# A change to a kernel

A Trainium2 kernel in raw Bass. Each change is traced through the code before it is run; then its result is given, and at the end why.

## The inputs

From the reference program:

~~~python
D_MODEL = 1024
BATCH = 1
SEQ = 256
DEPTH = 1
DEC_BATCH = 8
DEC_SEQ = 8
PAST_LEN = 2048
PAGE_SIZE = 128
HEAD_DIM = 64
MIX_WIDTH = D_MODEL
CONV_CH = MIX_WIDTH // 4
CONV_K = 31
NSA_HEADS = MIX_WIDTH // 2 // HEAD_DIM
NSA_KV_HEADS = max(1, NSA_HEADS // 4)
GQA_GROUP = NSA_HEADS // NSA_KV_HEADS
CMP_BLOCK = 64
SEL_BLOCK = 64
N_SEL = 16
WINDOW = 512
Q_BLOCK = 64
FORCE_SCORE = 1e4
RET_HEADS = MIX_WIDTH // 4 // HEAD_DIM
RET_CHUNK = 128
N_EXPERTS = 32
TOP_K = 4
D_FF = D_MODEL
SWIGLU_LIMIT = 7.0
SWIGLU_ALPHA = 1.702
MOE_BLOCK = 128
PLE_DIM = 256
DEEPNORM_ALPHA = (2 * DEPTH) ** 0.25
DEEPNORM_BETA = (8 * DEPTH) ** -0.25
LN_EPS = 1e-5
NEG_INF = -1e30
TINY = 1e-30
COL_CONV = 2 * CONV_CH
COL_Q = NSA_HEADS * HEAD_DIM
COL_KV = 6 * NSA_KV_HEADS * HEAD_DIM
COL_GATE = 3 * NSA_HEADS
COL_RET = 4 * RET_HEADS * HEAD_DIM
IN_COLS = COL_CONV + COL_Q + COL_KV + COL_GATE + COL_RET
kernel_name = 'hybrid_conv_nsa_retention_moe_decoder_step'
~~~

The reference program's inputs, by name, type and shape:

~~~text
x_prompt: float32 [1, 256, 1024]
x_sample: float32 [8, 8, 1024]
p_prompt: float32 [1, 1, 256, 256]
p_sample: float32 [1, 8, 8, 256]
cache_nsa_kv: float32 [1, 160, 128, 4, 2, 64]
cache_win_kv: float32 [1, 8, 512, 2, 2, 64]
state_ret: float32 [1, 8, 4, 64, 64]
state_conv: float32 [1, 8, 30, 256]
page_table: int32 [8, 16]
w_in: float32 [1, 1024, 2840]
w_out: float32 [1, 1024, 1024]
conv_w: float32 [1, 31, 256]
conv_b: float32 [1, 256]
conv_ln_g: float32 [1, 256]
conv_ln_b: float32 [1, 256]
ret_norm_g: float32 [1, 256]
ln1_g: float32 [1, 1024]
ln1_b: float32 [1, 1024]
w_router: float32 [1, 1024, 32]
b_router: float32 [1, 32]
w_up: float32 [1, 32, 1024, 2048]
b_up: float32 [1, 32, 2048]
w_down: float32 [1, 32, 1024, 1024]
b_down: float32 [1, 32, 1024]
w_ple: float32 [1, 256, 1024]
w_plg: float32 [1, 1024, 1024]
ln2_g: float32 [1, 1024]
ln2_b: float32 [1, 1024]
~~~

## The kernel

This version passes the check below. Parts that the changes do not touch are left out, as marked.

~~~python
import math
F = 4
D, NPR, NB, TS = 1024, 256, 8, 8
NSM = NB * TS
NT = NPR + NSM
KT = D // 128
HD, HEADS, KV, GQ = 64, 8, 2, 4
PAST, PAGE = 2048, 128
NPG = PAST // PAGE
WIN = 512
RH, CC, CK = 4, 256, 31
NE, TOPK, FF, PLE = 32, 4, 1024, 256
CAP = 128
ROUNDS = -(-NT // CAP)
ENTRY = 16
HALF = CAP // 2
ALPHA = 2 ** 0.25
EPS, TINY, NEG = 1e-5, 1e-30, -1e30
LIMIT, SALPHA = 7.0, 1.702
MT = [128, 128, 64]
TQ, TCK, TSK, TWK, TRQ, TRK, TA, TG, TCV, TSV, TWV, TGATE, TRV, TRG = 0, 4, 5, 6, 7, 9, 11, 13, 15, 16, 17, 18, 19, 21
NTILE = 23
def const_layout():
# ... lines 24 to 28 left out
    for group in (sizes, late):
        at = 0
# ... lines 31 to 35 left out
def constants():
# ... lines 37 to 57 left out
    ds = q[None, :] - q[:, None]
# ... lines 59 to 126 left out
def build(nc, A, O):
# ... lines 128 to 132 left out
    MUL, ADD, SUB, MAXOP = ALU.mult, ALU.add, ALU.subtract, ALU.max
    JOB = jobs()
    LAY, NCONST, NLATE, LATE = const_layout()
    TE, VE, SE, GE = nc.tensor, nc.vector, nc.scalar, nc.gpsimd
    ctx = ExitStack()
    with ctx:
        def sem(name):
            return ctx.enter_context(nc.semaphore(name))
        def many(name, n):
            return [sem(f"{name}{k}") for k in range(n)]
        SLOT = 2048
        YCOLS = 2 * D + 3 * 128
        SIZE = 52960 - 8 * SLOT - YCOLS
        with nc.sbuf_tensor("early", [128, 8 * SLOT], f32) as early_part, nc.sbuf_tensor("early_rows", [128, YCOLS], f32) as early_rows:
            pass
        w_hi = ctx.enter_context(nc.sbuf_tensor("w_hi", [128, 3, SLOT], f32r))
        w_lo = ctx.enter_context(nc.sbuf_tensor("w_lo", [128, 3, SLOT], f32r))
        x_split = ctx.enter_context(nc.sbuf_tensor("x_split", [128, 4, 8 * CAP], f32r))
        y_part = ctx.enter_context(nc.sbuf_tensor("y_part", [128, YCOLS], f32))
        arena = ctx.enter_context(nc.sbuf_tensor("arena", [128, SIZE], f32))
        page_ids = ctx.enter_context(nc.sbuf_tensor("page_ids", [1, NB * NPG], i32))
# ... lines 154 to 156 left out
        h_dram = nc.dram_tensor("h_dram", [NT, D], f32).ap()
        slot_dram = nc.dram_tensor("slot_dram", [CAP * ROUNDS * NE, ENTRY], i32).ap()
        y_dram = nc.dram_tensor("y_dram", [NT * TOPK, D], f32).ap()
        conv_w = ctx.enter_context(nc.sbuf_tensor("conv_w", [128, 2, CK + 1], f32))
        psum = ctx.enter_context(nc.psum_tensor("psum", [128, 8, 512], f32))
# ... lines 162 to 167 left out
        class Cut:
            def __init__(self, at, end, of=None):
                self.at, self.end, self.of = at, end, arena if of is None else of
            def take(self, *dims):
                a = self.of[:, self.at:self.at + math.prod(dims)]
                self.at += math.prod(dims)
                assert self.at <= self.end, (dims, self.at, self.end)
                return split(a, dims)
# ... lines 176 to 185 left out
        w_out = Cut(0, U0).take(KT, D)
        w_plg = Cut(0, 4 * SLOT, early_part).take(KT, D)
        w_ple = Cut(4 * SLOT, 5 * SLOT, early_part).take(2, D)
# ... lines 189 to 197 left out
        ident, ones = const("ident"), const("ones")
# ... lines 199 to 209 left out
        assert xc.at <= X0 + 3072 + 4096
        xc.at = X0 + 3072 + 4096
# ... lines 212 to 224 left out
        mx, nmx, sums, fac = sm.take(4), sm.take(4), sm.take(4), sm.take(4)
# ... lines 226 to 236 left out
        assert ru.at <= C0 - NPR and su.at <= C0 - NPR
        acc = Cut(U0, C0).take(3, D)
        h = Cut(U0 + 3 * D, C0).take(3, D)
        ln = Cut(R0, M0).take(2, D)
        ec = Cut(X0, SIZE)
        wr, br, pT = ec.take(KT, NE), ec.take(NE), ec.take(2, NT)
        bup = ec.take(NE, 16)
        NI = ROUNDS * NE
        Mk, G = ec.take(3, NE), ec.take(3, NE)
        lg, top8, idxf, neg_top = ec.take(NE), ec.take(3, 8), ec.take(3, TOPK), ec.take(3)
        g4, gsum = ec.take(3, TOPK), ec.take(3)
# ... lines 248 to 254 stand in the diff
        gg, uu = ec.take(8, CAP), ec.take(8, CAP)
        onehot, weighted = split(gg.rearrange("p a b -> p (a b)")[:, 0:3 * TOPK * NE], (3, TOPK, NE)), \
            split(uu.rearrange("p a b -> p (a b)")[:, 0:3 * TOPK * NE], (3, TOPK, NE))
        act_sb = Cut(U0 + 6 * D, C0).take(8, CAP)
        xg = ec.take(D)
        slots = ec.take(NI, ENTRY).bitcast(i32)
        entries = ec.take(3, TOPK, ENTRY).bitcast(i32)
        chunk_in = [arena[:, k * SLOT:(k + 1) * SLOT] for k in range(4)] + [arena[:, R0:R0 + SLOT], arena[:, M0:M0 + SLOT]]
        assert SLOT <= KT * NT and SLOT == 2 * D
        many_i = page_ids
# ... lines 265 to 271 stand in the diff
        const_in, late_in, x_in, ids_in = sem("const_in"), sem("late_in"), sem("x_in"), sem("ids_in")
        w_in_here, cmp_here, sel_here = many("w_in_here", 4), many("cmp_here", 2), many("sel_here", NB)
        batch_means = sem("batch_means")
        conv_in, vec_in, wout_in, plg_in, ple_in = sem("conv_in"), sem("vec_in"), sem("wout_in"), sem("plg_in"), sem("ple_in")
        sin_in, xrow_in, ln1_in, ln2_in, moe_in = sem("sin_in"), sem("xrow_in"), sem("ln1_in"), sem("ln2_in"), sem("moe_in")
        vnew_in = sem("vnew_in")
        conv_e, conv_ready = sem("conv_e"), sem("conv_ready")
        gsig_ready, qbd_ready = sem("gsig_ready"), sem("qbd_ready")
        means_ready, cmp_max, cmp_exp, pcm_ready = sem("means_ready"), sem("cmp_max"), sem("cmp_exp"), sem("pcm_ready")
        pgc_ready = sem("pgc_ready")
        s_max, s_exp, s_fac, s_scaled = sem("s_max"), sem("s_exp"), sem("s_fac"), sem("s_scaled")
        pmean_ready, pc_max, pc_exp, pc_ready = sem("pmean_ready"), sem("pc_max"), sem("pc_exp"), sem("pc_ready")
        p_max, p_exp, p_fac, p_scaled = sem("p_max"), sem("p_exp"), sem("p_fac"), sem("p_scaled")
        kd_ready, qd_ready, rets_ready = sem("kd_ready"), sem("qd_ready"), sem("rets_ready")
        ret_e, ret_done, convn_in, conv_sig, mix_ready = sem("ret_e"), sem("ret_done"), sem("convn_in"), sem("conv_sig"), sem("mix_ready")
        states_ready = sem("states_ready")
        h_ready, top_ready, top_exp, sig_e = sem("h_ready"), sem("top_ready"), sem("top_exp"), sem("sig_e")
        mask_ready, G_ready, items_ready, rank_ready = sem("mask_ready"), sem("G_ready"), sem("items_ready"), sem("rank_ready")
        w_here, hi_ready, lo_ready, chunk_used = many("w_here", 6), sem("hi_ready"), sem("lo_ready"), sem("chunk_used")
        act_hi_ready, act_lo_ready = sem("act_hi_ready"), sem("act_lo_ready")
# ... lines 292 to 298 stand in the diff
        rows_out, states_out, wincopy_out, conv_out = sem("rows_out"), sem("states_out"), sem("wincopy_out"), sem("conv_out")
        dve_step, act_step, pool_step, dve_loop, dve_tail = sem("dve_step"), sem("act_step"), sem("pool_step"), sem("dve_loop"), sem("dve_tail")
        def bank(job):
            return JOB[job] % 8
        def ps(job):
            return psum[:, bank(job), :]
        def full(eng, job):
            eng.wait_ge(bank_full[bank(job)], JOB[job] // 8 + 1)
        def freed(eng, job):
# ... lines 308 to 313 left out
            def seen(ins):
                n[0] += 1
                ins.then_inc(s, 1)
                eng.wait_ge(s, start + n[0])
            seen.count = n
            return seen
        PER = 12
# ... lines 321 to 323 left out
        def page_loader(eng):
            regs = [eng.alloc_register(f"page{n}") for n in range(4)]
            def page_loads(b, dst, part, here):
                with eng.Fori(0, NPG // 4) as k:
                    eng.load(regs, page_ids[0:1, bass.ds(k * 4 + b * NPG, 4)])
                    pages = [eng.snap(reg, min_val=0, max_val=A["pages"].shape[0] - 1) for reg in regs]
                    for n, page in enumerate(pages):
                        eng.dma_start(dst[:, bass.ds(k * 1024 + n * 256, 256)],
                                      A["pages"][bass.ds(page, 1), :, part * 256:part * 256 + 256].rearrange("a p n -> (a p) n"))\
                            .then_inc(here, 16)
# ... lines 334 to 339 left out
        def _(sp):
# ... lines 341 to 374 left out
            sp.wait_ge(rows_out, 16 * 13)
# ... lines 376 to 386 left out
            def weights_to(e, c, buf):
                if c < 8:
                    dst, src = chunk_in[buf], up[e, c] if isinstance(e, int) else up[bass.ds(e, 1), c].rearrange("e p n -> (e p) n")
                else:
                    dst = chunk_in[buf].rearrange("p (a n) -> p a n", a=2)
                    src = down[e, c - 8] if isinstance(e, int) else down[bass.ds(e, 1), c - 8].rearrange("e p a n -> (e p) a n")
# ... lines 393 to 404 left out
            def next_weights(s, e, c, buf):
                sp.wait_ge(lo_ready, s + 1)
# ... lines 407 to 437 left out
            sp.wait_ge(hu_turned, n_items * 2)
            sp.dma_start(ln2, A["ln"][:, 2:4]).then_inc(ln2_in, 16)
            sp.wait_ge(y_sent, n_items * 16 + 16)
# ... lines 441 to 446 left out
        def _(pe):
            def mm(out, lhsT, rhs, start, stop):
                return TE.matmul(out, lhsT, rhs, start=start, stop=stop, skip_group_check=True)
# ... lines 450 to 482 left out
            half = [slice(b2 * 64, b2 * 64 + 64) for b2 in range(2)]
# ... lines 484 to 516 left out
            def sample_output(p, b2):
                job, cols, b = ("o", p), half[b2], 2 * p + b2
# ... lines 519 to 628 left out
            for c in range(3):
# ... lines 630 to 653 left out
                if c < 2:
# ... lines 655 to 657 left out
                    for hh in range(RH):
                        last = mm(ps(job)[head(hh), (hh // 2) * 64:(hh // 2) * 64 + 64], kd[:, hh * 64:hh * 64 + 64],
# ... lines 660 to 668 left out
            for z in range(2):
                job = ("ri", z)
                open_bank(pe, job)
                for hh in (z, z + 2):
                    for b in range(NB):
                        last = mm(ps(job)[0:64, hh * 64:hh * 64 + 64], q_wide[head(hh), hh // 2, b],
                                  s_in[head(hh), hh // 2, b], b == 0, b == NB - 1)
                close(last, job)
            for hp in range(2):
                job = ("rS_s", hp)
                open_bank(pe, job)
                for hh in (2 * hp, 2 * hp + 1):
                    last = mm(ps(job)[head(hh), :], kd[0:64, hh * 64:hh * 64 + 64], v_wide[0:64, hh], True, True)
# ... lines 682 to 696 left out
            for m in range(3):
                freed(pe, ("mx", m))
                for c in range(2):
                    job = ("wo", m, c)
                    open_bank(pe, job)
                    for k in range(KT):
                        last = mm(ps(job)[0:MT[m], :], mixT[:, k, tok(m)], w_out[:, k, c * 512:c * 512 + 512], k == 0, k == KT - 1)
# ... lines 704 to 714 left out
            for m in range(3):
# ... lines 716 to 719 left out
                for k in range(KT):
                    last = mm(ps(job)[0:MT[m], 0:NE], hT[:, k, tok(m)], wr[:, k], k == 0, k == KT - 1)
# ... lines 722 to 724 left out
            def gated_embedding(m):
                for c in range(2):
                    for what, w, x, K in (("plg", w_plg, hT, KT), ("ple", w_ple, pT, 2)):
                        job = (what, m, c)
                        open_bank(pe, job)
                        for k in range(K):
                            last = mm(ps(job)[0:MT[m], :], x[:, k, tok(m)], w[:, k, c * 512:c * 512 + 512], k == 0, k == K - 1)
# ... lines 732 to 734 left out
            for m in range(3):
                job = ("rank", m)
                open_bank(pe, job)
                for j in range(m + 1):
                    w = const("lower") if j == m else ones
                    last = mm(ps(job)[0:MT[m], 0:NE], w[0:MT[j], 0:MT[m]], Mk[0:MT[j], j], j == 0, j == m)
# ... lines 741 to 743 left out
            for j in range(3):
                last = mm(ps(job)[:, 0:NE], ones[0:MT[j], :], Mk[0:MT[j], j], j == 0, j == 2)
# ... lines 746 to 755 left out
            for m in range(3):
                for c in range(2):
                    job = ("bd", m, c)
                    open_bank(pe, job)
                    close(mm(ps(job)[0:MT[m], :], GTs[0:NE, tok(m)], bdn[0:NE, c * 512:c * 512 + 512], True, True), job)
            for job in list(JOB)[-8:]:
                freed(pe, job)
            def turn_x(i):
                pe.wait_ge(xg_here, i * 16 + 16)
# ... lines 765 to 786 stand in the diff
                def product(passes):
                    for k in range(KT):
                        pe.wait_ge(hi_ready, s + (k + 1))
                        for n_pass, (x, w) in enumerate(passes):
                            if w is w_lo:
                                pe.wait_ge(lo_ready, s + (k + 1))
                            for n in range(4):
                                final = k == KT - 1 and n_pass == len(passes) - 1
                                last = mm(psum[0:CAP, n, :], x[:, k], w[:, k_at(k), n * 512:n * 512 + 512], k == 0 and n_pass == 0, final)
                                if final and n < 3:
                                    last.then_inc(up_done, 1)
                        last.then_inc(chunk_used, 1)
                first = 0 if isinstance(s, int) and s % (NE * PER) == 0 else 8
                def k_at(k):
                    return (first + k) % 3
                with pe.If(many_slots > 0):
# ... lines 803 to 825 stand in the diff
                    pe.wait_ge(turned_read, i * 2 + 2)
# ... lines 827 to 833 stand in the diff
                up_product(i0, i0 * PER, is_many(i0))
                turn_x(i0 + 1)
                item(i0, r == 0, 1)
                with pe.Fori(1, NE - 2) as e:
# ... lines 838 to 843 stand in the diff
            for r in range(1, ROUNDS):
                with pe.If(n_items > r * NE):
                    stream(r)
        @block.scalar
        def _(act):
            seen = steps(act, act_step)
            def root(n, v):
                act.wait_ge(var_ready, n + 1)
                SE.activation(v, v, ACT.Sqrt).then_inc(std_ready, 1)
            def take(job, *pairs):
                full(act, job)
                for dst, src in pairs:
                    last = SE.activation(dst, src, ACT.Copy)
                last.then_inc(bank_free[bank(job)], 1)
# ... lines 858 to 866 left out
            for j in range(NTILE):
                full(act, ("proj", j))
                scale = 0.125 if j in (TQ, TQ + 1, TQ + 2, TQ + 3, TRK, TRK + 1) else 1.0
                SE.activation(uT[:, j], ps(("proj", j))[:, 0:NT], ACT.Copy, scale=scale).then_inc(bank_free[bank(("proj", j))], 1)
# ... lines 871 to 874 left out
            SE.activation(uT[:, TG:TG + 2], uT[:, TG:TG + 2], ACT.Sigmoid).then_inc(conv_e, 1)
            for m in range(3):
# ... lines 877 to 881 left out
                SE.activation(gsig[0:M, m], gateR[0:M, m], ACT.Sigmoid).then_inc(gsig_ready, 1)
# ... lines 883 to 888 left out
            def exp_s(p, n):
                a, b = ((0, 576), (576, 2688))[n]
                act.wait_ge(s_max, 2 * p + n + 1)
                SE.activation(S[:, a:b], S[:, a:b], ACT.Exp, bias=nmx[:, n + 1:n + 2],
                              accum_out=sums[:, n + 1:n + 2]).then_inc(s_exp, 1)
            def scale_s(p, n):
                a, b = ((0, 576), (576, 2688))[n]
                act.wait_ge(s_fac, 2 * p + n + 1)
                SE.activation(S[:, a:b], S[:, a:b], ACT.Copy, scale=fac[:, n + 1:n + 2]).then_inc(s_scaled, 1)
            for p in range(4):
                exp_s(p, 0)
                act.wait_ge(cmp_max, p + 1)
                SE.activation(st, st, ACT.Exp, bias=nmx[:, 0:1], accum_out=sums[:, 0:1]).then_inc(cmp_exp, 1)
# ... lines 902 to 912 left out
            SE.activation(pcs, pcs, ACT.Exp).then_inc(pc_exp, 1)
            def soften(m):
                Kq = 128 * (m // 8 + 1)
                for b2 in range(2):
                    act.wait_ge(p_max, 2 * m + b2 + 1)
                    SE.activation(Sp[:, m % 4, b2, 0:Kq], Sp[:, m % 4, b2, 0:Kq], ACT.Exp, bias=nmxp[:, m % 4, b2:b2 + 1],
                                  accum_out=sump[:, m % 4, b2:b2 + 1]).then_inc(p_exp, 1)
            def scale_p(m):
                act.wait_ge(p_fac, m + 1)
                Kq = 128 * (m // 8 + 1)
                for b2 in range(2):
                    last = SE.activation(Sp[:, m % 4, b2, 0:Kq], Sp[:, m % 4, b2, 0:Kq], ACT.Copy, scale=facp[:, m % 4, b2:b2 + 1])
# ... lines 925 to 939 left out
            SE.activation(sig[:, 0:2], rgR[:, 0:2], ACT.Sigmoid).then_inc(ret_e, 1)
            SE.activation(sig[0:64, 2], rgR[0:64, 2], ACT.Sigmoid).then_inc(ret_e, 1)
# ... lines 942 to 945 left out
            for m in range(3):
# ... lines 947 to 949 left out
                SE.activation(sig[0:M, m], convR[0:M, m], ACT.Sigmoid).then_inc(conv_sig, 1)
            for m in range(3):
                root(6 + m, rstd2[0:MT[m]])
            for m in range(3):
                M = MT[m]
                act.wait_ge(top_ready, m + 1)
                SE.activation(g4[0:M, m], top8[0:M, m, 0:4], ACT.Exp, bias=neg_top[0:M, m:m + 1], accum_out=gsum[0:M, m:m + 1]).then_inc(top_exp, 1)
            for m in range(3):
                M = MT[m]
                for c in range(2):
# ... lines 960 to 963 left out
                    SE.activation(sg[0:M, 0:512], ps(job)[0:M], ACT.Sigmoid).then_inc(bank_free[bank(job)], 1)
            def high(s, at, buf):
                act.wait_ge(w_here[buf], s // 6 * 16 + 16)
                act.wait_ge(chunk_used, s + 1)
                SE.activation(w_hi[:, at], chunk_in[buf], ACT.Copy).then_inc(hi_ready, 1)
            act.wait_ge(states_out, 32)
            act.wait_ge(rows_out, 16 * 13)
            full(act, ("ple", 2, 1))
            def rows_copy(i):
                act.wait_ge(x_turned, i + 1)
                SE.activation(x_hi.rearrange("p (a k) n -> p a (k n)", a=2), psum[:, 6:8, :], ACT.Copy).then_inc(xhi_ready, 1)
            def hidden_copy(i, used):
                for n in range(4):
                    if n < 3:
                        act.wait_ge(up_done, i * 3 + (n + 1))
# ... lines 979 to 994 stand in the diff
                def part(t):
                    act.wait_ge(w_here[(8 + t) % 6], i * 32 + ((8 + t) // 6 * 16 + 16))
                    act.wait_ge(chunk_used, s + (t + 1))
                    SE.activation(w_hi[:, (8 + t) % 3], chunk_in[(8 + t) % 6], ACT.Copy).then_inc(hi_ready, 1)
# ... lines 999 to 1015 stand in the diff
                part(10)
                if end < NE - 1:
                    rows_copy(i + 2)
                part(11)
            def stream(r):
                i0 = r * NE
                for c in range(3):
                    high(i0 * PER + c, c % 3, c % 6)
                rows_copy(i0)
                for c in range(3, 8):
                    high(i0 * PER + c, c % 3, c % 6)
                hidden_copy(i0, i0 * PER + 8)
                rows_copy(i0 + 1)
                item(i0, True, 1)
                with act.Fori(1, NE - 2) as e:
                    item(i0 + e, False, 2)
                item(i0 + NE - 2, False, NE - 1)
                item(i0 + NE - 1, False, NE)
            stream(0)
            act.wait_ge(items_ready, 1)
            n_items = act.value_load(items_i[0:1, 0:1], min_val=NE, max_val=NI)
            for r in range(1, ROUNDS):
                with act.If(n_items > r * NE):
# ... lines 1039 to 1042 left out
        def _(dve):
            seen = steps(dve, dve_step)
            def take(job, *pairs):
                full(dve, job)
                for dst, src in pairs:
                    last = VE.tensor_copy(dst, src)
                last.then_inc(bank_free[bank(job)], 1)
                freed(dve, job)
# ... lines 1051 to 1056 left out
            def normed(seen, src, dst, n, width, mvt, stt, rs):
# ... lines 1058 to 1062 left out
                seen(VE.tensor_scalar(dst, src, mvt[:, 0:1], rs, SUB, MUL))
# ... lines 1064 to 1093 left out
            for kind, t in enumerate((TCK, TCV)):
# ... lines 1095 to 1098 left out
            for g in range(2):
                gp = slice(g * 64, g * 64 + 64)
# ... lines 1101 to 1112 left out
            def add_bias(p):
                if p:
                    full(dve, ("pt", p - 1, 5))
                for c in range(6):
# ... lines 1117 to 1122 left out
                    else:
                        at = 640 + 512 * (c - 2)
                        last = VE.scalar_tensor_tensor(out=S[:, at:at + 512], in0=ps(job), scalar=const("chunkbase")[:, c - 2:c - 1],
# ... lines 1126 to 1170 left out
            for p in range(4):
# ... lines 1172 to 1183 left out
                cols = slice(NPR + 16 * p, NPR + 16 * p + 16)
# ... lines 1185 to 1224 left out
            VE.tensor_tensor(pcs, pcs, mc8.unsqueeze(2).to_broadcast([128, 16, 4]), SUB).then_inc(pc_max, 1)
# ... lines 1226 to 1322 left out
            for m in range(3):
# ... lines 1324 to 1332 left out
                for hh in range(RH):
                    x = retR[0:M, m, hh * 64:hh * 64 + 64]
                    last = VE.tensor_scalar(x, x, mv[0:M, hh, 0:1], rstd[0:M, hh:hh + 1], SUB, MUL)
# ... lines 1336 to 1343 left out
            for m in range(3):
                M, job = MT[m], ("mx", m)
                t = slice(m * 128, m * 128 + M)
# ... lines 1347 to 1351 left out
            for m in range(3):
# ... lines 1353 to 1359 left out
                normed(seen, acc[0:M, m], h[0:M, m], 2, D, mv2[0:M], stats2[0:M], rstd2[0:M])
# ... lines 1361 to 1387 left out
            def gated_embedding(m):
                M = MT[m]
                for c in range(2):
                    cols = slice(c * 512, c * 512 + 512)
# ... lines 1392 to 1395 left out
                    VE.tensor_tensor(acc[0:M, m, cols], s, ps(job)[0:M], MUL).then_inc(bank_free[bank(job)], 1)
                    freed(dve, job)
                    seen(VE.scalar_tensor_tensor(out=acc[0:M, m, cols], in0=h[0:M, m, cols], scalar=ALPHA,
                                                 in1=acc[0:M, m, cols], op0=MUL, op1=ADD))
# ... lines 1400 to 1407 left out
            for m in range(3):
                freed(dve, ("rank", m))
            seen(VE.tensor_reduce(rank.rearrange("p m k -> p (m k)"), by_choice(weighted), AX, ADD))
            round_step = float(NE - CAP * NI)
            VE.tensor_scalar(past1, rank, CAP - 0.5, round_step, ALU.is_gt, MUL)
            VE.tensor_scalar(past2, rank, 2 * CAP - 0.5, round_step, ALU.is_gt, MUL)
            seen(VE.scalar_tensor_tensor(out=flat, in0=rank, scalar=float(NI), in1=idxf, op0=MUL, op1=ADD))
            seen(VE.tensor_tensor(flat, flat, past1, ADD))
            seen(VE.tensor_tensor(flat, flat, past2, ADD))
# ... lines 1417 to 1429 stand in the diff
            seen(VE.tensor_reduce(r1[:, 4:5], lg[:, 0:ROUNDS], AX, ADD))
            seen(VE.tensor_scalar(r1[:, 4:5], r1[:, 4:5], float(NE), None, MUL))
            VE.tensor_copy(items_i[0:1, 0:1], r1[0:1, 4:5]).then_inc(items_ready, 1)
            dve.wait_ge(top_exp, 3)
            seen(VE.reciprocal(gsum, gsum))
            seen(VE.tensor_tensor(g4, g4, gsum.unsqueeze(2).to_broadcast([128, 3, TOPK]), MUL))
            seen(VE.tensor_tensor(by_choice(weighted), by_choice(onehot),
                                  g4.rearrange("p m k -> p (m k)").unsqueeze(2).to_broadcast([128, 3 * TOPK, NE]), MUL))
            VE.tensor_reduce(G, weighted.rearrange("p m k e -> p m e k"), AX, ADD).then_inc(G_ready, 1)
# ... lines 1439 to 1441 left out
            take(("GT",), (GTs[0:NE], ps(("GT",))[0:NE, 0:NT]))
            for m in range(3):
                M = MT[m]
                for c in range(2):
                    job = ("bd", m, c)
                    full(dve, job)
                    a = acc[0:M, m, c * 512:c * 512 + 512]
                    VE.tensor_tensor(a, a, ps(job)[0:M], ADD).then_inc(bank_free[bank(job)], 1)
# ... lines 1450 to 1455 stand in the diff
            def low(s, at, buf):
                dve.wait_ge(hi_ready, s + 1)
                VE.tensor_tensor(w_lo[:, at], chunk_in[buf], w_hi[:, at].bitcast(f32), SUB).then_inc(lo_ready, 1)
            def is_many(i):
                return dve.value_load(many_i[0:1, bass.ds(i, 1)], min_val=0, max_val=1)
            def rows_low(i, many_slots):
                turned = psum[:, 6:8, :].rearrange("p a (k n) -> p (a k) n", n=CAP)
                with dve.If(many_slots > 0):
                    dve.wait_ge(xhi_ready, i + 1)
                    VE.tensor_tensor(x_lo, turned, x_hi.bitcast(f32), SUB).then_inc(xlo_ready, 1)
# ... lines 1466 to 1480 stand in the diff
                    dve.wait_ge(dve_loop, i * LINKS * 2 + (at + weight))
                    last = VE.tensor_scalar(g, g, LIMIT, None, ALU.min)
                    if g_done:
                        last.then_inc(g_ready, 1)
                    dve.wait_ge(turned_read, i * 2 + turned + bank_read - 1)
                    VE.tensor_scalar(u, u, LIMIT, -LIMIT, ALU.min, MAXOP).then_inc(dve_loop, weight)
                    dve.wait_ge(dve_loop, i * LINKS * 2 + (at + 2 * weight))
                    if g_done:
# ... lines 1489 to 1500 stand in the diff
                    with dve.If(many_slots > 0 if many_here else many_slots < 1):
                        cols = slice(0, CAP if many_here else HALF)
                        dve.wait_ge(dve_loop, i * LINKS * 2 + LINKS * 2)
# ... lines 1504 to 1515 stand in the diff
                def part(t):
# ... lines 1517 to 1540 stand in the diff
                for c in range(3):
                    low(i0 * PER + c, c % 3, c % 6)
# ... lines 1543 to 1555 stand in the diff
            for r in range(1, ROUNDS):
                with dve.If(n_items > r * NE):
                    stream(r)
            tail = steps(dve, dve_tail)
            dve.wait_ge(ln2_in, 16)
            for m in range(3):
                M = MT[m]
                a = acc[0:M, m]
                dve.wait_ge(y_here[m], 32 if m == 2 else 16)
                for k in range(TOPK):
                    row = (y_tok[m][:, k * D:(k + 1) * D] if m < 2 else
                           chunk_in[4 + k // 2][0:M, k % 2 * D:(k % 2 + 1) * D])
                    tail(VE.scalar_tensor_tensor(out=a, in0=row, scalar=g4[0:M, m, k:k + 1], in1=a, op0=MUL, op1=ADD))
                normed(tail, a, a, 2, D, mv2[0:M], stats2[0:M], rstd2[0:M])
# ... lines 1570 to 1572 left out
        def _(pool):
# ... lines 1574 to 1601 left out
            for m in range(2):
                pool.dma_start(O["nsa_p"][m * 128:m * 128 + 128], kvR[:, m, 0:4]).then_inc(rows_out, 16)
                pool.dma_start(O["win_p"][m * 128:m * 128 + 128], kvR[:, m, 4:6]).then_inc(rows_out, 16)
            pool.dma_start(O["nsa_s"], kvR[0:64, 2, 0:4]).then_inc(rows_out, 16)
            for b in range(NB):
                rows = kvR[b * TS:(b + 1) * TS, 2, 4:6].rearrange("p a b -> p (a b)")
                pool.dma_start(O["win_s"][b, WIN - TS:WIN], rows).then_inc(rows_out, 16)
# ... lines 1609 to 1616 left out
            for m in range(3):
                for k in range(TOPK):
                    pool.indirect_dma_start(out=slot_dram, out_offset=bass.IndirectOffsetOnAxis(ap=flat_i[0:MT[m], m, k:k + 1], axis=0),
                                            in_=entries[0:MT[m], m, k], in_offset=None).then_inc(slots_full, 16)
            pool.wait_ge(slots_full, 16 * 3 * TOPK)
            pool.dma_start(slots, slot_dram.rearrange("(p n) c -> p n c", p=CAP)).then_inc(y_sent, 16)
            pool.wait_ge(y_sent, 16)
            pool.wait_ge(h_stored, 48)
            pool.wait_ge(xg_clear, 1)
            def gather(i):
                pool.indirect_dma_start(out=xg, out_offset=None, in_=h_dram,
                                        in_offset=bass.IndirectOffsetOnAxis(ap=slots[:, i, 0:1].bitcast(u32), axis=0),
                                        bounds_check=NT - 1, oob_is_err=False).then_inc(xg_here, 16)
            def scatter(i):
                pool.wait_ge(y_ready, i + 1)
                pool.indirect_dma_start(out=y_dram, out_offset=bass.IndirectOffsetOnAxis(ap=slots[:, i, 1:2].bitcast(u32), axis=0),
                                        in_=y_rows, in_offset=None, bounds_check=NT * TOPK - 1, oob_is_err=False).then_inc(y_sent, 16)
            def stream(r):
                i0 = r * NE
                if r:
                    pool.wait_ge(x_turned, i0)
                gather(i0)
                for e in range(1, NE):
                    pool.wait_ge(x_turned, i0 + e)
                    gather(i0 + e)
                    if e >= 2:
                        scatter(i0 + e - 2)
                scatter(i0 + NE - 2)
                scatter(i0 + NE - 1)
            stream(0)
            pool.wait_ge(items_ready, 1)
            n_items = pool.value_load(items_i[0:1, 0:1], min_val=NE, max_val=NI)
            for r in range(1, ROUNDS):
                with pool.If(n_items > r * NE):
# ... lines 1651 to 1656 left out
            pool.wait_ge(rows_out, 16 * 13)
# ... lines 1658 to 1660 left out
def lay_out(x):
# ... lines 1662 to 1664 left out
    rows = np.concatenate([a["x_prompt"].reshape(NPR, D), a["x_sample"].reshape(NSM, D)])
    pr = np.concatenate([a["p_prompt"].reshape(NPR, PLE), a["p_sample"].reshape(NSM, PLE)])
    w = a["w_in"][0]
    at = {}
    o = 0
    for name, n in (("a", 256), ("g", 256), ("q", 512), ("kv", 768), ("gate", 24), ("rq", 256), ("rk", 256), ("rv", 256), ("rg", 256)):
        at[name] = w[:, o:o + n]
# ... lines 1672 to 1674 left out
    cols = [q[:, :, i].reshape(D, 128) for i in range(4)] + [kv[:, 0], kv[:, 2], kv[:, 4]]
    cols += [at["rq"], at["rk"], at["a"], at["g"], kv[:, 1], kv[:, 3], kv[:, 5], at["gate"], np.zeros((D, 104), w.dtype), at["rv"], at["rg"]]
    cols = np.concatenate(cols, 1)
# ... lines 1678 to 1733 left out
~~~

## The check

Each version is built for the chip and then run in the instruction-level simulator with its race detector on. The run must end, and the outputs must be finite and agree with the reference within bounds. A version can fail by a data race, a semaphore race, a deadlock, NaN or inf, wrong values, a read of memory that it has not written, or a refusal by the build. The simulator fills memory that was never written with NaN and refuses most reads of bytes that still belong to an earlier tile.

## Change 1, to the kernel above

~~~diff
--- before.py
+++ after.py
@@ -248,7 +248,7 @@
         rank, past1, past2, flat = ec.take(3, TOPK), ec.take(3, TOPK), ec.take(3, TOPK), ec.take(3, TOPK)
         r1 = ec.take(8)
         stats2, mv2, rstd2 = ec.take(2, 6), ec.take(2), ec.take(1)
-        turner, turn_fold, few, many_f = ec.take(HALF), ec.take(HALF), ec.take(NI + 8), ec.take(NI + 8)
+        folder, many_f = ec.take(HALF), ec.take(NI + 8)
         GTs = ec.take(NT)
         hu = ec.take(2 * FF)
         ln2 = split(hu, (2, D))
@@ -265,7 +265,7 @@
         bdn = hu[:, 0:D]
         sg = hu[:, D:2 * D]
         assert ec.at <= SIZE
-        y_rows = y_part[:, 0:D]
+        y_rows, y_low = y_part[:, 0:D], y_part[0:HALF, D:2 * D]
         y_tok = [arena[:, 0:2 * SLOT], arena[:, 2 * SLOT:4 * SLOT]]
         x_hi, x_lo, act_hi, act_lo = (x_split[:, k].rearrange("p (k n) -> p k n", k=8) for k in range(4))
         bank_full, bank_free = many("bank_full", 8), many("bank_free", 8)
@@ -292,7 +292,7 @@
         h_stored, slots_clear, entries_in, flat_ready = sem("h_stored"), sem("slots_clear"), sem("entries_in"), sem("flat_ready")
         slots_full, xg_clear, xg_here = sem("slots_full"), sem("xg_clear"), sem("xg_here")
         x_turned, xhi_ready, xlo_ready = sem("x_turned"), sem("xhi_ready"), sem("xlo_ready")
-        up_done, hu_ready, turner_ready = sem("up_done"), sem("hu_ready"), sem("turner_ready")
+        up_done, hu_ready, folder_ready, y_half = sem("up_done"), sem("hu_ready"), sem("folder_ready"), sem("y_half")
         hu_turned, turned_read, g_ready, e_ready, act_ready = sem("hu_turned"), sem("turned_read"), sem("g_ready"), sem("e_ready"), sem("act_ready")
         y_stored, var_ready, std_ready = sem("y_stored"), sem("var_ready"), sem("std_ready")
         y_ready, y_sent, y_here, y_out = sem("y_ready"), sem("y_sent"), many("y_here", 3), sem("y_out")
@@ -765,22 +765,22 @@
                 for k in range(KT):
                     last = turn(psum[:, 6 + k // 4, (k % 4) * CAP:(k % 4 + 1) * CAP], xg[:, k * 128:k * 128 + 128])
                 last.then_inc(x_turned, 1)
-            def turn_half(rhs, inc):
+            def turn_half(rhs, to):
                 for s in range(2):
                     for j in range(8):
                         cols = hu[:, 2 * j * 128 + s:2 * (j + 1) * 128:2]
-                        last = mm(psum[:, 6 + s, j * HALF:(j + 1) * HALF], cols, rhs, True, True)
-                last.then_inc(hu_turned, inc)
-            def turn_hidden(i, many_slots, x_next):
+                        last = mm(psum[:, to + s, j * HALF:(j + 1) * HALF], cols, rhs, True, True)
+                return last
+            def turn_hidden(i, many_slots, x_next, begin):
                 pe.wait_ge(hu_ready, i * 4 + 4)
-                pe.wait_ge(turner_ready, i + 1)
                 pe.wait_ge(xlo_ready, x_next)
                 with pe.If(many_slots > 0):
-                    turn_half(turner, 1)
-                    pe.wait_ge(turned_read, i * 2 + 1)
-                    turn_half(ident[:, HALF:CAP], 1)
+                    turn_half(ident[:, 0:HALF], 6).then_inc(hu_turned, 1)
+                    if not begin:
+                        pe.wait_ge(y_ready, i)
+                    turn_half(ident[:, HALF:CAP], 4).then_inc(hu_turned, 1)
                 with pe.If(many_slots < 1):
-                    turn_half(turner, 2)
+                    turn_half(folder, 6).then_inc(hu_turned, 2)
             def up_product(i, s, many_slots):
                 pe.wait_ge(xhi_ready, i + 1)
                 pe.wait_ge(xlo_ready, i + 1)
@@ -803,23 +803,29 @@
                     product(((x_hi, w_hi), (x_lo, w_hi), (x_hi, w_lo)))
                 with pe.If(many_slots < 1):
                     product(((x_hi, w_hi), (x_hi, w_lo)))
-            def down_product(i, s, first):
+            def down_product(i, s, first, many_slots):
                 pe.wait_ge(act_hi_ready, i + 1)
                 pe.wait_ge(act_lo_ready, i + 1)
-                for q in range(4):
-                    at = (first + q) % 3
-                    pe.wait_ge(hi_ready, s + (q + 1))
-                    for n_pass, (x, w) in enumerate(((act_hi, w_hi), (act_lo, w_hi), (act_hi, w_lo))):
-                        if w is w_lo:
-                            pe.wait_ge(lo_ready, s + (q + 1))
-                        for a, c in ((0, 0), (0, 1), (1, 0), (1, 1)):
-                            last = mm(psum[0:CAP, 4 + c, :], x[:, 2 * q + a], w[:, at, a * D + c * 512:a * D + c * 512 + 512],
-                                      q == 0 and n_pass == 0 and a == 0, q == 3 and n_pass == 2 and a == 1)
-                    last.then_inc(chunk_used, 1)
+                def product(passes):
+                    for q in range(4):
+                        at = (first + q) % 3
+                        pe.wait_ge(hi_ready, s + (q + 1))
+                        for n_pass, (x, w) in enumerate(passes):
+                            if w is w_lo:
+                                pe.wait_ge(lo_ready, s + (q + 1))
+                            for a, c in ((0, 0), (0, 1), (1, 0), (1, 1)):
+                                last = mm(psum[0:CAP, 4 + c, :], x[:, 2 * q + a], w[:, at, a * D + c * 512:a * D + c * 512 + 512],
+                                          q == 0 and n_pass == 0 and a == 0, q == 3 and n_pass == len(passes) - 1 and a == 1)
+                        last.then_inc(chunk_used, 1)
+                with pe.If(many_slots > 0):
+                    product(((act_hi, w_hi), (act_lo, w_hi), (act_hi, w_lo)))
+                with pe.If(many_slots < 1):
+                    product(((act_hi, w_hi), (act_hi, w_lo)))
             def is_many(i):
                 return pe.value_load(many_i[0:1, bass.ds(i, 1)], min_val=0, max_val=1)
             def item(i, begin, end):
-                turn_hidden(i, is_many(i), i + 1 if end == NE else i + 2)
+                here = is_many(i)
+                turn_hidden(i, here, i + 1 if end == NE else i + 2, begin)
                 if end < NE:
                     up_product(i + 1, i * PER + 8, is_many(i + 1))
                 if end < NE - 1:
@@ -827,7 +833,7 @@
                     turn_x(i + 2)
                 if not begin:
                     pe.wait_ge(y_ready, i)
-                down_product(i, i * PER + (16 if end < NE else 8), 16 if end < NE else 8)
+                down_product(i, i * PER + (16 if end < NE else 8), 16 if end < NE else 8, here)
             def stream(r):
                 i0 = r * NE
                 turn_x(i0)
@@ -838,6 +844,7 @@
                     item(i0 + e, False, 2)
                 item(i0 + NE - 2, False, NE - 1)
                 item(i0 + NE - 1, False, NE)
+            pe.wait_ge(folder_ready, 1)
             pe.wait_ge(items_ready, 1)
             n_items = pe.value_load(items_i[0:1, 0:1], min_val=NE, max_val=NI)
             stream(0)
@@ -979,16 +986,32 @@
                     else:
                         act.wait_ge(chunk_used, used + 3)
                     SE.activation(hu[0:CAP, n * 512:n * 512 + 512], psum[0:CAP, n, :], ACT.Copy).then_inc(hu_ready, 1)
-            def result_copy(i, used):
-                act.wait_ge(chunk_used, used + 3)
-                act.wait_ge(y_sent, i * 16 + 16)
-                SE.activation(y_rows.rearrange("p (c n) -> p c n", c=2), psum[:, 4:6, :], ACT.Copy).then_inc(y_ready, 1)
-            def squash(i):
-                act.wait_ge(g_ready, i + 1)
-                SE.activation(act_sb, gg, ACT.Sigmoid, scale=SALPHA).then_inc(e_ready, 1)
-            def hidden_high(i):
-                act.wait_ge(act_ready, i + 1)
-                SE.activation(act_hi, act_sb, ACT.Copy).then_inc(act_hi_ready, 1)
+            def is_many(i):
+                return act.value_load(many_i[0:1, bass.ds(i, 1)], min_val=0, max_val=1)
+            def result_copy(i, used, many_slots):
+                with act.If(many_slots > 0):
+                    act.wait_ge(chunk_used, used + 3)
+                    act.wait_ge(y_sent, i * 16 + 16)
+                    SE.activation(y_rows[:, 0:512], psum[:, 4, :], ACT.Copy).then_inc(y_half, 1)
+                    SE.activation(y_rows[:, 512:D], psum[:, 5, :], ACT.Copy).then_inc(y_ready, 1)
+                with act.If(many_slots < 1):
+                    act.wait_ge(chunk_used, used + 3)
+                    act.wait_ge(y_sent, i * 16 + 16)
+                    SE.activation(y_low.rearrange("p (c n) -> p c n", c=2), psum[HALF:CAP, 4:6, :], ACT.Copy).then_inc(y_half, 1)
+            def squash(i, many_slots):
+                with act.If(many_slots > 0):
+                    act.wait_ge(g_ready, i + 1)
+                    SE.activation(act_sb, gg, ACT.Sigmoid, scale=SALPHA).then_inc(e_ready, 1)
+                with act.If(many_slots < 1):
+                    act.wait_ge(g_ready, i + 1)
+                    SE.activation(act_sb[:, :, 0:HALF], gg[:, :, 0:HALF], ACT.Sigmoid, scale=SALPHA).then_inc(e_ready, 1)
+            def hidden_high(i, many_slots):
+                with act.If(many_slots > 0):
+                    act.wait_ge(act_ready, i + 1)
+                    SE.activation(act_hi, act_sb, ACT.Copy).then_inc(act_hi_ready, 1)
+                with act.If(many_slots < 1):
+                    act.wait_ge(act_ready, i + 1)
+                    SE.activation(act_hi[:, :, 0:HALF], act_sb[:, :, 0:HALF], ACT.Copy).then_inc(act_hi_ready, 1)
             def item(i, begin, end):
                 s = i * PER + 8
                 n = PER if end < NE else 4
@@ -999,17 +1022,18 @@
                 for t in range(3):
                     part(t)
                 if not begin:
-                    result_copy(i - 1, s)
+                    result_copy(i - 1, s, is_many(i - 1))
+                here = is_many(i)
                 if n == 4:
-                    squash(i)
-                    hidden_high(i)
+                    squash(i, here)
+                    hidden_high(i, here)
                     part(3)
-                    result_copy(i, s + 4)
+                    result_copy(i, s + 4, here)
                     return
                 part(3)
-                squash(i)
+                squash(i, here)
                 part(4)
-                hidden_high(i)
+                hidden_high(i, here)
                 for t in range(5, 10):
                     part(t)
                 hidden_copy(i + 1, s + 8)
@@ -1417,13 +1441,12 @@
             VE.tensor_copy(flat_i[:, :, :], flat).then_inc(flat_ready, 1)
             job = ("count",)
             full(dve, job)
-            seen(VE.memset(few, 0.0))
+            seen(VE.memset(many_f, 0.0))
             for n in range(ROUNDS):
-                last = VE.tensor_scalar(few[:, n * NE:(n + 1) * NE], ps(job)[:, 0:NE], float(CAP * n + HALF), -1.0, ALU.is_gt, ADD)
+                last = VE.tensor_scalar(many_f[:, n * NE:(n + 1) * NE], ps(job)[:, 0:NE], float(CAP * n + HALF), None, ALU.is_gt)
             seen(last)
-            seen(VE.tensor_scalar(many_f, few, 1.0, None, ADD))
             seen(VE.tensor_copy(many_i[0:1, 0:NI + 8], many_f[0:1]))
-            seen(VE.tensor_scalar(turn_fold, ident[:, HALF:CAP], -1.0, None, MUL))
+            VE.tensor_tensor(folder, ident[:, 0:HALF], ident[:, HALF:CAP], ADD).then_inc(folder_ready, 1)
             VE.tensor_reduce(r1[:, 3:4], ps(job)[:, 0:NE], AX, MAXOP).then_inc(bank_free[bank(job)], 1)
             freed(dve, job)
             seen(VE.tensor_scalar(lg[:, 0:ROUNDS], const("iota")[:, 0:ROUNDS], float(CAP), r1[:, 3:4], MUL, ALU.is_lt))
@@ -1450,6 +1473,9 @@
                     freed(dve, job)
             dve.wait_ge(G_ready, 1)
             VE.memset(gg, 0.0)
+            VE.memset(act_sb, 0.0)
+            dve.wait_ge(rows_out, 16 * 13)
+            VE.memset(y_rows[HALF:CAP], 0.0)
             VE.memset(act_lo.bitcast(f32), 0.0)
             seen(VE.memset(r1[:, 6:7], 0.0))
             VE.memset(r1[:, 6:7], 0.0).then_inc(chunk_used, 3)
@@ -1466,15 +1492,12 @@
                 with dve.If(many_slots < 1):
                     dve.wait_ge(xhi_ready, i + 1)
                     VE.tensor_tensor(x_hi[:, :, HALF:], turned[:, :, 0:HALF], x_hi[:, :, 0:HALF].bitcast(f32), SUB).then_inc(xlo_ready, 1)
-            def set_turner(i):
-                VE.scalar_tensor_tensor(out=turner, in0=turn_fold, scalar=few[:, bass.ds(i, 1)], in1=ident[:, 0:HALF], op0=MUL, op1=ADD)\
-                    .then_inc(turner_ready, 1)
             LINKS = 5
             def hidden_rows(i, e, many_slots):
                 bias = bup[:, bass.ds(e, 1)].rearrange("p a (s j) -> p (a s) j", s=2)
-                sums = [psum[:, 6 + s, :].rearrange("p (j n) -> p j n", j=8) for s in range(2)]
-                def half(cols, turned, bank_read, g_done, weight, at):
+                def half(cols, at_bank, turned, bank_read, g_done, weight, at):
                     dve.wait_ge(hu_turned, i * 2 + turned)
+                    sums = [psum[:, at_bank + s, :].rearrange("p (j n) -> p j n", j=8) for s in range(2)]
                     g, u = gg[:, :, cols], uu[:, :, cols]
                     VE.tensor_tensor(g, sums[0], bias[:, 0].unsqueeze(2).to_broadcast([128, 8, HALF]), ADD).then_inc(dve_loop, weight)
                     VE.tensor_tensor(u, sums[1], bias[:, 1].unsqueeze(2).to_broadcast([128, 8, HALF]), ADD).then_inc(turned_read, bank_read)
@@ -1489,12 +1512,12 @@
                         dve.wait_ge(g_ready, i + 1)
                     return g, u
                 with dve.If(many_slots > 0):
-                    g, u = half(slice(0, HALF), 1, 1, False, 1, 0)
+                    g, u = half(slice(0, HALF), 6, 1, 1, False, 1, 0)
                     VE.scalar_tensor_tensor(out=u, in0=u, scalar=1.0, in1=g, op0=ADD, op1=MUL).then_inc(dve_loop, 1)
-                    g, u = half(slice(HALF, CAP), 2, 1, True, 1, 3)
+                    g, u = half(slice(HALF, CAP), 4, 2, 1, True, 1, 3)
                     VE.scalar_tensor_tensor(out=u, in0=u, scalar=1.0, in1=g, op0=ADD, op1=MUL).then_inc(dve_loop, 5)
                 with dve.If(many_slots < 1):
-                    g, u = half(slice(0, HALF), 1, 2, True, 2, 0)
+                    g, u = half(slice(0, HALF), 6, 1, 2, True, 2, 0)
                     VE.scalar_tensor_tensor(out=u, in0=u, scalar=1.0, in1=g, op0=ADD, op1=MUL).then_inc(dve_loop, 6)
             def hidden_product(i, many_slots):
                 for many_here in (True, False):
@@ -1504,12 +1527,18 @@
                         dve.wait_ge(e_ready, i + 1)
                         VE.tensor_tensor(act_sb[:, :, cols], uu[:, :, cols], act_sb[:, :, cols], MUL).then_inc(act_ready, 1)
             def hidden_low(i, many_slots):
-                for many_here in (True, False):
-                    with dve.If(many_slots > 0 if many_here else many_slots < 1):
-                        cols = slice(0, CAP if many_here else HALF)
-                        dve.wait_ge(act_hi_ready, i + 1)
-                        VE.tensor_tensor(act_lo[:, :, cols], act_sb[:, :, cols], act_hi[:, :, cols].bitcast(f32), SUB).then_inc(act_lo_ready, 1)
-            def item(i, e, end):
+                with dve.If(many_slots > 0):
+                    dve.wait_ge(act_hi_ready, i + 1)
+                    VE.tensor_tensor(act_lo, act_sb, act_hi.bitcast(f32), SUB).then_inc(act_lo_ready, 1)
+                with dve.If(many_slots < 1):
+                    dve.wait_ge(act_hi_ready, i + 1)
+                    VE.tensor_tensor(act_hi[:, :, HALF:], act_sb[:, :, 0:HALF], act_hi[:, :, 0:HALF].bitcast(f32), SUB).then_inc(act_lo_ready, 1)
+            def result_sum(i, many_slots):
+                with dve.If(many_slots < 1):
+                    dve.wait_ge(y_half, i + 1)
+                    VE.tensor_tensor(y_rows[0:HALF].rearrange("p (c n) -> p c n", c=2), psum[0:HALF, 4:6, :],
+                                     y_low.rearrange("p (c n) -> p c n", c=2), ADD).then_inc(y_ready, 1)
+            def item(i, e, begin, end):
                 s = i * PER + 8
                 n = PER if end < NE else 4
                 here = is_many(i)
@@ -1517,24 +1546,23 @@
                     low(s + t, (8 + t) % 3, (8 + t) % 6)
                 for t in range(3):
                     part(t)
+                if not begin:
+                    result_sum(i - 1, is_many(i - 1))
                 hidden_rows(i, e, here)
                 if n == 4:
                     hidden_product(i, here)
                     hidden_low(i, here)
                     part(3)
+                    result_sum(i, here)
                     return
                 part(3)
                 hidden_product(i, here)
                 part(4)
                 hidden_low(i, here)
-                for t in range(5, 8):
+                for t in range(5, 11):
                     part(t)
-                set_turner(i + 1)
-                part(8)
-                part(9)
                 if end < NE - 1:
                     rows_low(i + 2, is_many(i + 2))
-                part(10)
                 part(11)
             def stream(r):
                 i0 = r * NE
@@ -1543,13 +1571,12 @@
                 rows_low(i0, is_many(i0))
                 for c in range(3, 8):
                     low(i0 * PER + c, c % 3, c % 6)
-                set_turner(i0)
                 rows_low(i0 + 1, is_many(i0 + 1))
-                item(i0, 0, 1)
+                item(i0, 0, True, 1)
                 with dve.Fori(1, NE - 2) as e:
-                    item(i0 + e, e, 2)
-                item(i0 + NE - 2, NE - 2, NE - 1)
-                item(i0 + NE - 1, NE - 1, NE)
+                    item(i0 + e, e, False, 2)
+                item(i0 + NE - 2, NE - 2, False, NE - 1)
+                item(i0 + NE - 1, NE - 1, False, NE)
             dve.wait_ge(items_ready, 1)
             n_items = dve.value_load(items_i[0:1, 0:1], min_val=NE, max_val=NI)
             stream(0)
~~~

### Trace

1. Hunks in order.
- H1: `turner, turn_fold, few` go; `folder` [128, 64] is new. The arena use shrinks.
- H2: `y_low = y_part[0:HALF, D:2*D]` is new, beside `y_rows` in columns 0:D.
- H3: `turner_ready` goes; `folder_ready` and `y_half` are new.
- H4 (PE): `turn_half` takes a bank. The many branch writes banks 6,7, then 4,5 after `y_ready >= i`. The few branch uses `folder`. The waits on `turner_ready` and `turned_read, i*2+1` go.
- H5 (PE): `down_product` has 3 passes (many) or 2 (few); `item` loads `here`.
- H6, H7 (PE): `here` is passed on; one wait on `folder_ready`.
- H8, H9 (ACT): `is_many` is new, a `value_load` of `many_i`. `result_copy`, `squash` and `hidden_high` branch on it; `y_half` increments.
- H10 (DVE): `many_f` is computed directly; `folder` is written.
- H11 (DVE): `memset(act_sb)`, a wait on `rows_out`, `memset(y_rows[HALF:CAP])`.
- H12, H13 (DVE): `set_turner` goes; `half` takes a bank, 6 or 4.
- H14 to H16 (DVE): the few branch of `hidden_low` writes `act_hi[:, :, HALF:]`; `result_sum` is new; `rows_low(i+2)` moves after `part(10)`.

2. Values. Before, few items had `few = -1`, so `turner = turn_fold*(-1) + ident[:, 0:64]`, the sum of the two identity halves. That equals `folder`. Many items had `few = 0`, giving `ident[:, 0:HALF]`. `many_f` is the same 0/1. In the few branch of the down product, columns 0:64 of `act_hi` hold the high part and 64:128 the remainder. PSUM rows 0:64 plus rows 64:128 give the product, and `result_sum` adds them. The arithmetic agrees.

3. `folder`. DVE writes it with `then_inc(folder_ready, 1)`; PE waits for 1 before `stream(0)`. Both inputs start at partition 0. Ordered.

4. ACT's read of `many_i`. DVE writes it in `seen(VE.tensor_copy(many_i[0:1, 0:NI + 8], ...))`, then increments `items_ready`. ACT calls `stream(0)` before its own `act.wait_ge(items_ready, 1)`. Is the first `is_many(0)` ordered after the write? ACT has by then passed `rows_copy(0)` with `x_turned >= 1`. PE increments `x_turned` in `stream(0)`, after `pe.wait_ge(items_ready, 1)`. The chain closes it. The index `i - 1` is used only when `begin` is false, so it is at least 0.

5. Counts of `y_half` and `y_ready`. Many: ACT adds 1 to each. Few: ACT adds 1 to `y_half`, and DVE adds 1 to `y_ready`. After item i both reach i+1. Two engines now increment `y_ready`. Can item 1's increment come before item 0's? `result_copy(1)` waits `y_sent >= 32`, which needs `scatter(0)`, which waits `y_ready >= 1`. The same chain holds at i = 15 (`y_sent >= 256`) and i = 31 (512). Each value has one source.

6. Banks 4,5 as the target of the second half. With `s = 12i+8`, `result_copy(i-1, s)` waits `chunk_used >= 12i+11`: 3 preset, 8 from the first up product, and 12 per item through i-1. That is the end of `down_product(i-1)`. PE's turn into 4,5 waits `y_ready >= i`, so the readers of item i-1 are done. DVE reads 4,5 after `hu_turned >= 2i+2`. `down_product(i)` overwrites them after `act_lo_ready >= i+1`, which DVE issues behind `dve_loop` and `turned_read` waits on those reads. For item 0 the banks were freed by `freed(pe, job)`. For item 32, PE's `hu_ready` wait leads through ACT's `high`, with `chunk_used` past `down_product(31)`. That `chunk_used` count alone does not order DVE's `result_sum(31)`. However, `turn_hidden(32)` also waits `xlo_ready >= 34`, which DVE issues after `result_sum(31)` on its in-order queue. Whether round 1 runs depends on a count above 128.

7. Bank collision within the result. In the many branch both copies are on ACT, with `y_ready` on the second. In the few branch DVE reads quadrants 0,1 of banks 4,5 after `y_half`, that is, after ACT's read of quadrants 2,3 completes. No overlap in time.

8. Deadlock. DVE's `result_sum(i-1)` follows `part(2)` of item i and needs ACT's `result_copy(i-1)`, which follows ACT's `part(2)`. `down_product(i-1)` uses chunks 12i+4 to 12i+7, already split in item i-1. `scatter(i-2)` needs `x_turned >= i`, met long before. PE's new `y_ready >= i` wait therefore resolves without PE. The moved `rows_low(i+2)` follows `low(s+10)`, which needs `hi_ready >= s+11`. ACT's `part(10)` needs `chunk_used >= s+11`, the end of `up_product(i+1)`, and precedes `rows_copy(i+2)`. `down_product(i)` needs `lo_ready` up to s+12; DVE's `part(11)` follows `rows_low(i+2)`, which needs `turn_x(i+2)`, issued before the down product. No cycle forms.

9. `y_rows` and `y_low`. `result_sum(i)` writes `y_rows[0:HALF]` after `y_half >= i+1`, behind ACT's `y_sent >= 16i+16`, so `scatter(i-1)` has finished reading. ACT's next write of `y_low` waits on `scatter(i)`, behind `result_sum(i)`. `scatter` reads all 128 rows. Rows 64:128 come from the new memset, which precedes the `seen` memset and the `chunk_used += 3` that ACT waits through. After a many item these rows are stale but finite, and they belong to empty slots; the clearing of `slot_dram` is left out.

10. The new memsets against earlier users. `y_part` shares bytes with `early_rows`; the wait `rows_out >= 208` (4 + 1 + 8 DMAs) covers the row stores, and they do not depend on this point. Other users of `y_part` are left out. `act_sb` lies at `U0 + 6*D`, just past `acc` and `h`. Its memset is issued before that wait. Which earlier buffers occupy these bytes is left out, so the printed lines show no conflict. The first loop write, `squash(0)`, waits `g_ready`, which comes after the `seen` memset.

11. `act_hi`. DVE's few write reads `act_hi[:, :, 0:64]` after `act_hi_ready >= i+1` and writes the disjoint 64:128. Is PE finished with item i-1's `act_hi`? ACT has passed `result_copy(i-1)` before `hidden_high(i)`. All 128 columns are written before `act_lo_ready`.

12. Legality. ACT copies from PSUM partitions 64:128 to SBUF partitions 0:64; both start on a quadrant boundary. The Trainium skill does not say whether ScalarE may shift partitions this way. `result_sum` has one PSUM input, as the Trainium skill's page "PSUM — Partial Sum Buffer" requires, and one SBUF input. Each turn matmul writes 64 columns of one bank without accumulating. ACT's added `value_load` calls use registers, whose limit the Trainium skill does not say.

13. Weighing. No printed line yields a certain fault. The riskiest new access is PE's write into banks 4,5 in `turn_hidden`, closed by `pe.wait_ge(y_ready, i)`. The remaining risks are the `act_sb` memset ahead of the `rows_out` wait and a refusal over ACT's partition shift or registers. The forecast is a pass.

Verdict before the run: it passes the check (chance of passing: 66 in 100).

### Result

The version passed the check. It also gave the right result on a Trainium2 chip.

## Why change 1 passed

A near version read memory that it had not written, or went out of bounds:

~~~text
RuntimeError: Attempt to read data for sbuf tensor y_part (id: 11) accessed memory that's potentially conflicting with
  - early_rows (line 146, 
~~~

From that version to this one (the hunks that bear on the fault; 2 others are left out):

~~~diff
--- before.py
+++ after.py
@@ -1471,4 +1475,6 @@
             VE.memset(gg, 0.0)
             VE.memset(act_sb, 0.0)
+            dve.wait_ge(rows_out, 16 * 13)
+            VE.memset(y_rows[HALF:CAP], 0.0)
             VE.memset(act_lo.bitcast(f32), 0.0)
             seen(VE.memset(r1[:, 6:7], 0.0))
~~~

The weak place is `scatter`, which reads `in_=y_rows`, all 128 partitions of `y_part[:, 0:D]`. Before the change, `result_copy` copied `psum[:, 4:6, :]` into all 128 partitions for every item, so the read was always covered. Now an item in the `many_slots < 1` branch writes only `y_low` (ACT) and `y_rows[0:HALF]` (`result_sum`). Partitions 64 to 127 get no write until an item takes the other branch.

`VE.memset(y_rows[HALF:CAP], 0.0)` covers them. It precedes the `seen` memset and the `then_inc(chunk_used, 3)` that `result_copy` waits through, so it lands before `y_ready` lets `scatter(0)` start. `dve.wait_ge(rows_out, 16 * 13)` holds it behind the 13 row stores, some of which likely read the same bytes: they read `kvR`, whose placement is not printed.

The near version lacks both lines. Its message refuses a read of `y_part` that conflicts with `early_rows`. The rule is the one the check states: most reads of bytes that still belong to an earlier tile are refused, and the message names `early_rows` as the earlier tensor. The message names no instruction. `scatter` is the likely reader, because the other printed read, `y_low` in `result_sum`, follows ACT's write.

The near version on a chip: not run. The stale rows likely belong to empty slots that `bounds_check` with `oob_is_err=False` drops, but the clearing of `slot_dram` is not printed.

The trace in hindsight. Step 9 decided it: `scatter` reads 128 rows, and the new memset supplies rows 64:128. One statement in step 2 is not exact: `many_f` is the same 0/1 only in its first `NI` entries, since the last 8 were 1 before (`few` set to 0, plus 1) and are 0 now; no printed `is_many` reads them. Step 13 named banks 4,5 as the riskiest access, while the near version broke at `y_rows`.

The build and the chip result settle the doubts of step 12: ScalarE's copy from partitions 64:128 to 0:64, and its registers. The clean race check settles the `act_sb` memset for the simulated run.

Step 10 rested on left-out lines for the earlier users of `y_part` and `act_sb`; step 9 did for the empty slots. Step 6's ordering for item 32 matters only in a second round, and no run shows whether one occurred.

To carry over. When a new branch writes only part of a buffer that a DMA still reads whole, check who writes the remaining partitions under that tensor's name before the first read. If the bytes are reused from an earlier tensor, check also that the filling write waits for the earlier readers.
